# A change to a kernel

A Trainium2 kernel in raw Bass. Each change is traced through the code before it is run; then its result is given, and at the end why.

## The inputs

From the reference program:

~~~python
D_MODEL = 1024
BATCH = 1
SEQ = 1024
DEPTH = 1
DEC_BATCH = 8
DEC_SEQ = 4
PAST_LEN = 4096
PAGE_SIZE = 128
EPS = 1e-6
M_HEADS = 4
M_HD = 128
M_DIM = M_HEADS * M_HD
M_CONV = 4
M_CHUNK = 64
N_HEADS = 8
N_KV = 2
N_HPG = N_HEADS // N_KV
N_HD = 64
N_DIM = N_HEADS * N_HD
CMP_BLK = 32
SEL_BLK = 64
TOPK = 16
WINDOW = 512
SEL_QBLK = 64
WIN_QBLK = 128
FORCE_SCORE = 1e4
NB = 32
MAX_DIST = 1024
MEM_LEN = 256
X_HEADS = 4
X_HD = D_MODEL // X_HEADS
D_FF = 2816
F_CONV = 3
IN_SIZES = (M_DIM, M_DIM, M_HEADS, M_HEADS, M_DIM, N_DIM, 2 * N_KV * N_HD, 2 * N_KV * N_HD, 2 * N_KV * N_HD, 3 * N_HEADS, D_MODEL, D_MODEL)
IN_DIM = 3 * M_DIM + 2 * M_HEADS + N_DIM + 6 * N_KV * N_HD + 3 * N_HEADS + 2 * D_MODEL
kernel_name = 'hybrid_mlstm_nsa_decoder_step'
~~~

The reference program's inputs, by name, type and shape:

~~~text
x_prompt: float32 [1, 1024, 1024]
x_sample: float32 [8, 4, 1024]
mem_prompt: float32 [1, 256, 1024]
cache_nsa_kv: float32 [1, 320, 128, 4, 2, 64]
cache_win_kv: float32 [1, 8, 512, 2, 2, 64]
state_mlstm_C: float32 [1, 8, 4, 128, 128]
state_mlstm_n: float32 [1, 8, 4, 128]
state_mlstm_m: float32 [1, 8, 4]
state_mlstm_conv: float32 [1, 8, 3, 512]
state_ffn_conv: float32 [1, 8, 2, 2816]
cache_mem_kv: float32 [1, 8, 256, 2, 4, 256]
page_table: int32 [8, 32]
rel_bias: float32 [32, 8]
norms: float32 [1, 6, 1024]
w_in: float32 [1, 1024, 4896]
m_gate_b: float32 [1, 2, 4]
m_conv_w: float32 [1, 4, 512]
m_conv_b: float32 [1, 512]
m_wq: float32 [1, 4, 128, 128]
m_wk: float32 [1, 4, 128, 128]
m_norm: float32 [1, 4, 128]
cmp_w1: float32 [1, 2, 2048, 64]
cmp_w2: float32 [1, 2, 64, 64]
cmp_pe: float32 [1, 2, 32, 64]
w_up_m: float32 [1, 512, 1024]
w_up_n: float32 [1, 512, 1024]
w_out: float32 [1, 1024, 1024]
x_wq: float32 [1, 1024, 1024]
x_wkv: float32 [1, 1024, 2048]
x_wo: float32 [1, 1024, 1024]
f_wu: float32 [1, 1024, 2816]
f_wg: float32 [1, 1024, 2816]
f_wd: float32 [1, 2816, 1024]
f_conv_w: float32 [1, 3, 2816]
f_conv_b: float32 [1, 2816]
~~~

## The kernel

This version passes the check below. Parts that the changes do not touch are left out, as marked.

~~~python
from contextlib import ExitStack, contextmanager
import concourse.bass as bass
import numpy as np
from concourse import mybir
F32 = mybir.dt.float32
I32 = mybir.dt.int32
F32R = mybir.dt.float32r
ACT = mybir.ActivationFunctionType
ALU = mybir.AluOpType
AX = mybir.AxisListType
ds = bass.ds
P = 128
D = 1024
KD = D // P
TP = 1024
NTILE = TP // P
NSEQ, TS = 8, 4
NS = NSEQ * TS
T = TP + NS
NG = 3
GW = T // NG
EPS = 1e-6
MH, MD = 4, 128
NH, HD = 8, 64
NPAIR = NH // 2
# ... lines 26 to 29 left out
PAST, PAGE = 4096, 128
NPAGE = PAST // PAGE
# ... lines 32 to 37 left out
CMP_SCALE = float(HD) ** -0.5
# ... lines 39 to 61 left out
    def link(self, ins):
        self.n += 1
        ins.then_inc(self.sem, 1)
        self.eng.wait_ge(self.sem, self.base + self.n)
# ... lines 66 to 80 left out
    last = [n for n in numbers if n + 1 not in numbers]
# ... lines 82 to 84 left out
def stage(nc, name):
    mine, used = ExitStack(), []
    def sem(n):
        used.append(mine.enter_context(nc.semaphore(f"{name}_{n}")))
# ... lines 89 to 100 left out
def front(nc, A, K, consts, gains, pages, x, high, low, wlow, extra, ring, tokm, tokn, zm, zn, zhalf, hm, cw, gb, sm, psum):
# ... lines 102 to 115 left out
    with stage(nc, "front") as (ctx, sem):
# ... lines 117 to 121 left out
        names = ("consts_loaded", "gains_loaded", "pages_loaded", "cleared", "unit_set", "sq_ready", "sq_used", "x_high", "x_low", "w_high", "w_low",
                 "unit_done", "tile_ready", "drained", "mean_ready", "root_ready", "rstd_ready", "row_ready", "row_copied",
                 "normed", "spilled", "chunk_high", "chunk_low", "chunk_ready", "chunk_drained", "gates_loaded", "gate_steps",
                 "gate_exp", "gate_ln", "conv_steps", "conv_ready", "silu_done", "wqk_loaded")
        S = {m: sem(m) for m in names}
# ... lines 127 to 189 left out
                    last = nc.tensor.matmul(psum[:, SS, c:c + m], rstd[0:m, t:t + 1].to_broadcast([m, P]), K["ident"][0:m, 0:m],
                                            start=True, stop=True)
# ... lines 192 to 243 left out
        def _(act):
# ... lines 245 to 251 left out
            def drain(s):
# ... lines 253 to 261 left out
                nc.scalar.activation(dst, x, ACT.Copy, scale=rstd[0:m, t:t + 1]).then_inc(S["drained"], 1)
# ... lines 263 to 282 left out
            for k in range(KD):
# ... lines 284 to 287 left out
                nc.scalar.activation(high[:, k, :], x[:, k, :], ACT.Copy, scale=gains[:, 0, k:k + 1]).then_inc(S["x_high"], 1)
# ... lines 289 to 292 left out
            nc.scalar.activation(rstd[:, 0:NTILE], rstd[:, 0:NTILE], ACT.Sqrt).then_inc(S["root_ready"], 1)
            nc.scalar.activation(rstd[0:NS, NTILE:n], rstd[0:NS, NTILE:n], ACT.Sqrt).then_inc(S["root_ready"], 1)
# ... lines 295 to 319 left out
            for j in range(2, nchunk):
# ... lines 321 to 327 left out
                if 7 <= j < 7 + MH:
                    act.wait_ge(S["conv_ready"], j - 6)
                    nc.scalar.activation(hm[:, j - 7, 0:TP], hm[:, j - 7, 0:TP], ACT.Silu).then_inc(S["silu_done"], 1)
# ... lines 331 to 336 left out
        def _(ve):
# ... lines 338 to 346 left out
            def drain_chunk(j):
                ve.wait_ge(S["chunk_ready"], j + 1)
                dst = (zm[:, j, :] if j < 4 else zn[:, j - 4, :]).rearrange("p (g t) -> p g t", g=NG)
                scale = CMP_SCALE if 4 <= j < 4 + NPAIR else 1.0
# ... lines 351 to 363 left out
            nc.vector.tensor_scalar(rstd[:, 0:NTILE], psum[:, SS, 0:NTILE], 1.0 / D, EPS, ALU.mult, ALU.add).then_inc(S["mean_ready"], 1)
            nc.vector.tensor_scalar(rstd[0:NS, NTILE:n], psum[0:NS, SS, NTILE:n], 1.0 / D, EPS, ALU.mult, ALU.add).then_inc(S["mean_ready"], 1)
            ve.wait_ge(S["root_ready"], 2)
            nc.vector.reciprocal(rstd[:, 0:NTILE], rstd[:, 0:NTILE])
            nc.vector.reciprocal(rstd[0:NS, NTILE:n], rstd[0:NS, NTILE:n]).then_inc(S["rstd_ready"], 1)
# ... lines 369 to 391 left out
            def convolve(c):
# ... lines 393 to 400 left out
                ins.then_inc(S["conv_ready"], 1)
# ... lines 402 to 413 left out
def mlstm(nc, A, O, K, N, zm, zn, hm, cw, wqk, tokm, tokn, sm, pages, psum):
    lf, b, a = sm["lf"], sm["b"], sm["a"]
    n = NTILE + 1
    R = NTILE * MH
    with stage(nc, "mlstm") as (ctx, sem):
        sb = lambda n, s: ctx.enter_context(nc.sbuf_tensor(n, s, F32))
        qT, kt = sb("qT", [P, MH, TP]), sb("kt", [P, NTILE, MH, MD])
        assert nc.sbuf_base == N["kv_at"] + 4 * NPAGE * 2 * PAGE
        kT = sb("kT", [P, MH, TP])
# ... lines 423 to 427 left out
        rows = sb("rows", [R, 2, 64 + P])
        m1, lasts, mc = sb("m1", [P, R]), sb("lasts", [P, 2, R]), sb("mc", [P, n, MH])
        M, ML, ex = sb("M", [P, R]), sb("ML", [P, R]), sb("ex", [P, 4, R])
        den, ss, r2, fac = sb("den", [P, R]), sb("ss", [P, R]), sb("r2", [P, R]), sb("fac", [P, R])
        sq = sb("sqs", [P, MH, MD])
        assert nc.sbuf_base <= W1_AT
        names = ("loaded", "conv_kept", "staged", "conv_steps", "conv_ready", "silu_done", "steps", "cum_ready",
                 "og_scaled", "ones_set", "q_ready", "k_ready", "q_copied", "k_copied", "kt_ready", "kt_copied",
# ... lines 436 to 442 stand in the diff
        wide = lambda bank: psum[:, bank:bank + 2, :].rearrange("p b (h t) -> p (b h) t", h=2)[:, :, 0:MD + 1]
        row4 = lambda bank: psum[:, bank, :].rearrange("p (h t) -> p h t", h=MH)
        per_all = lambda v: v.unsqueeze(1).to_broadcast([P, MH, P])
        va = lambda i, h: tokm[:, i, C_V + h * (MD + 1):C_V + (h + 1) * (MD + 1)]
# ... lines 447 to 457 stand in the diff
        def pages_over_keys(eng, done):
            later = range(NPAGE // 2, NPAGE)
            page = page_numbers(nc, eng, pages, NPAGE // 2, NPAGE // 2, N["n_pool"])
            for i in range(NTILE):
                eng.wait_ge(S["kw_ready"], i + 1)
                for e in (2 * i, 2 * i + 1):
                    first_page(eng, later[e], page[e], done)
        def pages_over_queries(eng, some, done):
            page = page_numbers(nc, eng, pages, some[0], len(some), N["n_pool"])
            eng.wait_ge(S["inter_ready"], NTILE)
            for e, g in zip(some, page):
                first_page(eng, e, g, done)
        @block.sync
        def _(sp):
            sp.dma_start(xs[:, :, :, 0:3], A["m_state"]).then_inc(S["loaded"], 16)
            sp.dma_start(mnorm[:, :, :], A["m_norm"].partition_broadcast(P)).then_inc(S["loaded"], 16)
            sp.dma_start(O["p_mconv"], zm[:, :, TP - 3:TP]).then_inc(S["conv_kept"], 16)
            sp.dma_start(N["w1"][:, :, :, :], A["cmp_w1"]).then_inc(N["w1_ahead"], 16)
            sp.wait_ge(S["staged"], 4)
            sp.dma_start(O["s_mconv"], xs[:, :, :, TS:TS + 3]).then_inc(S["stored"], 16)
            sp.wait_ge(S["conv_kept"], 16)
            sp.dma_start(N["C"][:, :, :, :], A["s_C0"]).then_inc(N["C_ahead"], 16)
            sp.dma_start(O["zkv"], zn[:, 4:8, :]).then_inc(S["stored"], 16)
# ... lines 481 to 487 stand in the diff
            sp.dma_start(O["p_m"], mc[0:1, NTILE, :]).then_inc(S["stored"], 16)
            sp.wait_ge(S["stored"], 112)
        @block.gpsimd
        def _(pool):
# ... lines 492 to 494 left out
            def weigh_keys(i):
# ... lines 496 to 499 left out
                w = chunks(ex[:, WL, :])[:, i, :].unsqueeze(2).to_broadcast([P, MH, MD])
# ... lines 501 to 504 left out
            def gate(i):
                pool.wait_ge(S["og_scaled"], i + 1)
                pool.wait_ge(S["ss_ready"], i + 1)
                nc.gpsimd.tensor_tensor(chunk(num, i), chunk(num, i), tokm[:, i, C_OG:C_OG + 512].rearrange("p (h v) -> p h v", h=MH), ALU.mult
                                        ).then_inc(S["gated"], 1)
            def scale(i):
                nc.gpsimd.tensor_tensor(chunk(num, i), chunk(num, i), chunks(fac[:, :])[:, i, :].unsqueeze(2).to_broadcast([P, MH, MD]), ALU.mult
                                        ).then_inc(S["scaled_pool"], 1)
            weigh_keys(0)
            for i in range(1, NTILE):
                weigh_keys(i)
                scale_output_gate(i - 1)
                if i >= 3:
                    gate(i - 3)
# ... lines 519 to 530 stand in the diff
                for j, (ready, copied) in enumerate((("q_ready", "q_copied"), ("k_ready", "k_copied"))):
                    if h:
                        pe.wait_ge(S[copied], h)
                    for c in range(2):
                        last = nc.tensor.matmul(psum[:, 2 * j + c, :], wqk[:, j, h, :], hm[:, h, c * 512:(c + 1) * 512], start=True, stop=True)
                    last.then_inc(S[ready], 1)
            def turn_keys(h):
                pe.wait_ge(S["k_copied"], h + 1)
                for c in range(2):
                    if h:
                        pe.wait_ge(S["kt_copied"], 2 * h - 1 + c)
                    for i in range(4):
                        t = 4 * c + i
                        last = nc.tensor.transpose(psum[:, 4 + c, i * P:(i + 1) * P], kT[:, h, t * P:(t + 1) * P], K["ident"][:, :])
# ... lines 545 to 551 left out
                    last = nc.tensor.matmul(psum[:, 0, h * P:(h + 1) * P], K["ident"][0:R, r:r + 1].to_broadcast([R, P]), rows[:, 1, 64:64 + P],
                                            start=True, stop=True)
# ... lines 554 to 561 left out
            def update(i):
                pe.wait_ge(S["kw_ready"], i + 1)
                if i:
                    pe.wait_ge(S["C_ready"], i + 1)
                for h in range(MH):
                    last = nc.tensor.matmul(wide(2)[:, h, :], kw[:, i % 2, h, :], va(i, h), start=True, stop=True)
                last.then_inc(S["update_ready"], 1)
            def from_state(i):
                pe.wait_ge(S["C_ready"], i + 1)
                if i:
                    pe.wait_ge(S["num_ready"], i)
# ... lines 573 to 575 left out
            def from_chunk(i):
# ... lines 577 to 579 left out
                else:
                    pe.wait_ge(S["intra_copied"], 2 * i)
# ... lines 582 to 590 left out
            nc.tensor.transpose(psum[0:R, GATE, P:2 * P], a[:, 0:NTILE, :].rearrange("p t h -> p (t h)"), K["ident"][:, :]
                                ).then_inc(S["rows_ready"], 1)
# ... lines 593 to 597 left out
            nc.tensor.transpose(psum[:, GATE, 256:256 + R], rows[:, 0, 64:64 + P], K["ident"][0:R, 0:R]).then_inc(S["m1_ready"], 1)
# ... lines 599 to 601 left out
            nc.tensor.matmul(psum[:, GATE, 320:320 + R], K["last"][:, :], m1[:, :], start=True, stop=True)
            nc.tensor.matmul(psum[:, GATE, 320 + R:320 + 2 * R], K["last"][:, :], b[:, 0:NTILE, :].rearrange("p t h -> p (t h)"),
# ... lines 604 to 606 left out
            nc.tensor.transpose(psum[0:R, GATE, 384:384 + P], mc[:, 0:NTILE, :].rearrange("p i h -> p (i h)"), K["ident"][:, :]
# ... lines 608 to 612 left out
            for i in range(NTILE):
                from_chunk(i)
                update(i)
                if i + 2 < NTILE:
                    spread_maxima(i + 2)
                from_state(i)
                if i + 2 < NTILE:
                    scores(i + 2)
            pe.wait_ge(S["C_ready"], NTILE + 1)
# ... lines 622 to 638 stand in the diff
            def queries_keys(h):
                act.wait_ge(S["q_ready"], h + 1)
                nc.scalar.activation(qT[:, h, :].rearrange("p (c t) -> p c t", c=2), psum[:, 0:2, :], ACT.Copy).then_inc(S["q_copied"], 1)
                act.wait_ge(S["k_ready"], h + 1)
                nc.scalar.activation(kT[:, h, :].rearrange("p (c t) -> p c t", c=2), psum[:, 2:4, :], ACT.Copy, scale=MD ** -0.5
# ... lines 644 to 654 left out
            def copy_numerators(i):
                act.wait_ge(S["intra_ready"], i + 1)
                nc.scalar.activation(chunk(num, i), wide(6)[:, :, 0:MD], ACT.Copy).then_inc(S["intra_copied"], 1)
                nc.scalar.activation(den[:, MH * i:MH * (i + 1)], wide(6)[:, :, MD], ACT.Copy).then_inc(S["intra_copied"], 1)
            def squares(i):
                act.wait_ge(S["num_ready"], i + 1)
                if i:
                    act.wait_ge(S["ss_ready"], i)
                for h in range(MH):
# ... lines 664 to 669 stand in the diff
            queries_keys(2)
            turned_keys(1)
# ... lines 672 to 677 stand in the diff
            exponents(0)
            exponents(1)
            for i in range(NTILE):
# ... lines 681 to 695 stand in the diff
            def convolve_sample():
                for c in range(4):
                    nc.vector.tensor_copy(xs[:, c, :, 3:3 + TS], zm[:, c, TP:T].rearrange("p (b t) -> p b t", t=TS)).then_inc(S["staged"], 1)
                ve.wait_ge(S["staged"], 4)
                ve.wait_ge(S["loaded"], 32)
# ... lines 701 to 708 left out
                nc.vector.tensor_copy(hm[:, :, TP:T].rearrange("p c (b t) -> p c b t", t=TS), ys[:, :, :, :]).then_inc(S["conv_ready"], 1)
            def decays(i):
# ... lines 711 to 713 left out
                nc.vector.tensor_tensor(dec[:, i % 2, :, :], per_all(K["causal_t"][:, :]), row4(0), ALU.subtract).then_inc(S["dec_ready"], 1)
            def weigh_scores(i):
                ve.wait_ge(S["exp_done"], i + 1)
                ve.wait_ge(S["score_ready"], i + 1)
                nc.vector.tensor_tensor(dec[:, i % 2, :, :], dec[:, i % 2, :, :], row4(1), ALU.mult).then_inc(S["weighted"], 1)
            def next_state(i):
                ve.wait_ge(S["update_ready"], i + 1)
                ve.wait_ge(S["inter_ready"], i + 1)
                for h in range(MH):
                    r = MH * i + h
                    ins = nc.vector.scalar_tensor_tensor(out=C[:, h, :], in0=C[:, h, :], scalar=ex[:, SL, r:r + 1], in1=wide(2)[:, h, :],
                                                         op0=ALU.mult, op1=ALU.add)
                ins.then_inc(S["C_ready"], 1)
                ve.wait_ge(S["C_ready"], i + 2)
            def numerators(i):
                ve.wait_ge(S["intra_copied"], 2 * (i + 1))
                for h in range(MH):
                    r = MH * i + h
                    x, d = num[:, h, i * P:(i + 1) * P], den[:, r:r + 1]
                    nc.vector.scalar_tensor_tensor(out=d, in0=wide(4)[:, h, MD:MD + 1], scalar=ex[:, SC, r:r + 1], in1=d, op0=ALU.mult, op1=ALU.add)
                    ins = nc.vector.scalar_tensor_tensor(out=x, in0=wide(4)[:, h, 0:MD], scalar=ex[:, SC, r:r + 1], in1=x, op0=ALU.mult, op1=ALU.add)
                ins.then_inc(S["num_ready"], 1)
# ... lines 736 to 751 left out
            nc.vector.tensor_copy(m1[:, :], psum[:, GATE, 256:256 + R]).then_inc(S["m1_copied"], 1)
            ve.wait_ge(S["last_ready"], 1)
            car = Chain(ve, S["carried"])
            car.link(nc.vector.tensor_copy(lasts[:, :, :].rearrange("p k r -> p (k r)"), psum[:, GATE, 320:320 + 2 * R]))
# ... lines 756 to 761 left out
            nc.vector.tensor_tensor(rows[:, 1, 64:64 + P], rows[:, 0, 64:64 + P], psum[0:R, GATE, 384:384 + P], ALU.max).then_inc(S["mrows_ready"], 1)
            car.link(nc.vector.tensor_tensor(M[:, :], m1[:, :], before, ALU.max))
            nc.vector.tensor_tensor(ex[:, SC, :], before, M[:, :], ALU.subtract).then_inc(S["ex_ready"], 1)
            nc.vector.scalar_tensor_tensor(out=ex[:, EMT, :], in0=M[:, :], scalar=-1.0, in1=flat(b), op0=ALU.mult, op1=ALU.subtract).then_inc(S["ex_ready"], 1)
            nc.vector.tensor_tensor(ex[:, WL, :], flat(a), ML[:, :], ALU.subtract).then_inc(S["ex_ready"], 1)
            nc.vector.tensor_tensor(ex[:, SL, :], before, ML[:, :], ALU.subtract).then_inc(S["ex_ready"], 1)
            decays(0)
# ... lines 769 to 805 stand in the diff
NCMP = TP // CB
STRIPW, CSTRIPW, WSTRIPW = TP, NCMP + 4 * (NTILE - 1), WIN + P
def first_layer(nc, w1, psum, bank, at, width, kv, rows):
    for j in range(CB // 2):
        for g in range(2):
# ... lines 811 to 818 left out
def states_and_blocks(nc, A, O, K, N, zn, hm, tokm, sm, pages, ring, tile_at, spare, psum):
# ... lines 820 to 822 left out
    with stage(nc, "sab") as (ctx, sem):
# ... lines 824 to 852 left out
        num, sq = sb("num", [NS, MH, MD]), sb("sq", [NS, MH, MD])
# ... lines 854 to 856 left out
        sc, wl, sl, emt, r1, r2, nq = (sb(n, [NS, MH]) for n in ("sc", "wl", "sl", "emt", "r1", "r2", "nq"))
# ... lines 858 to 864 left out
        S = {n: sem(n) for n in names}
# ... lines 866 to 868 left out
        last = NTILE
        a, b = sm["a"][0:NS, last, :], sm["b"][0:NS, last, :]
        ones, ident = K["ones"], K["ident"]
# ... lines 872 to 889 left out
        def turn_pairs(copy, kv):
            for g in range(2):
                for odd in range(2):
                    copy(pairs[odd * HD:(odd + 1) * HD, kv, g, 0:NPR],
                         zn[g * HD:(g + 1) * HD, Q_KCMP - 4 + kv, odd:TP:2]).then_inc(S["turned_pairs"], 1)
# ... lines 895 to 924 left out
        def _(pe):
# ... lines 926 to 953 left out
                pe.wait_ge(S["w_loaded"], 16)
                nc.tensor.matmul(psum[:, 2, 0:NCMP], w2[:, 0, :], act_own[:, 0, :], start=True, stop=True)
                for r in range(0, P, NCMP):
                    mm = nc.tensor.matmul(psum[r:r + NCMP, 2, P:2 * P], act_own[:, 1, :], w2[:, 1, :], start=True, stop=True)
                mm.then_inc(S["own2_ready"], 1)
# ... lines 959 to 966 stand in the diff
                if n == 1:
                    pe.wait_ge(S["qk_copied"], 3)
                    pe.wait_ge(S["q_read"], 1)
                elif n == 2:
                    pe.wait_ge(S["act_ready"], kv + 1)
                elif n:
# ... lines 973 to 992 left out
            def from_state(heads):
                pe.wait_ge(N["C_ahead"], 16)
# ... lines 995 to 1017 left out
            def update(q):
                pe.wait_ge(S["masked_ready"], q + 1)
                if q == 0:
                    pe.wait_ge(S["num_read"], 1)
                if q >= 2:
                    pe.wait_ge(S["updated"], q - 1)
                for h in range(MH):
                    mm = nc.tensor.matmul(psum[:, 6 + q % 2, h * MD:(h + 1) * MD], kwm[:, q % 2, h * MD:(h + 1) * MD], va[:, h, 0:MD],
                                          start=True, stop=True)
                mm.then_inc(S["update_ready"], 1)
            def turn_out():
# ... lines 1029 to 1031 left out
                mm.then_inc(S["turned"], 1)
# ... lines 1033 to 1069 left out
        def _(act):
# ... lines 1071 to 1089 left out
            nc.scalar.activation(kT[:, :, :], heads(psum[:, 3, P:2 * P]), ACT.Copy, scale=k).then_inc(S["qk_copied"], 1)
            nc.scalar.activation(kw[:, :, :], heads(psum[0:NS, 4, :]), ACT.Copy, scale=k).then_inc(S["qk_copied"], 1)
# ... lines 1092 to 1108 left out
            for n in range(1, NSEQ):
# ... lines 1110 to 1114 left out
                if n == 2:
                    act.wait_ge(S["square_ready"], 1)
                    nc.scalar.activation(r1[:, :], r1[:, :], ACT.Sqrt).then_inc(S["root_ready"], 1)
# ... lines 1118 to 1120 left out
        def _(ve):
# ... lines 1122 to 1125 left out
            def blocks(n):
                ve.wait_ge(S["layer2_ready"], n + 1)
                nc.vector.tensor_copy(N["kc"][:, n, :], psum[:, 2, 0:NB])
                nc.vector.tensor_copy(N["vc"][:, n, :], psum[:, 2, P:2 * P]).then_inc(S["copied"], 1)
# ... lines 1130 to 1134 left out
            def update(q):
                ve.wait_ge(S["update_ready"], q + 1)
                if q + 2 < NSEQ:
                    mask(q + 2)
                ch.link(nc.vector.tensor_tensor(C[:, q, :, :], C[:, q, :, :], slb[:, q, :].unsqueeze(2).to_broadcast([P, MH, MD]), ALU.mult))
                nc.vector.tensor_tensor(C[:, q, :, :], C[:, q, :, :], heads(psum[:, 6 + q % 2, :]), ALU.add).then_inc(S["updated"], 1)
            nc.vector.memset(va[:, :, MD], 1.0)
            nc.vector.tensor_tensor(tmp[:, :, :], per_all(ident[0:NS, 0:NS]), per_head(a, NS), ALU.mult).then_inc(S["diag_a_ready"], 1)
# ... lines 1143 to 1178 left out
            nc.vector.tensor_copy(N["vcmp"], psum[:, 2, P:2 * P]).then_inc(S["copied"], 1)
# ... lines 1180 to 1192 left out
            signal(nc.vector.tensor_scalar(r1[:, :], r1[:, :], 1.0 / MD, EPS, ALU.mult, ALU.add), "square_ready")
# ... lines 1194 to 1199 left out
            for n in range(2, 6):
                blocks(n)
                update(2 * n - 4)
                if n == 2:
                    ve.wait_ge(S["root_ready"], 1)
# ... lines 1205 to 1209 left out
                if n == 4:
                    ve.wait_ge(S["turned"], 1)
# ... lines 1212 to 1218 left out
    last = list(x.ap[-1])
# ... lines 1220 to 1231 left out
    after = dict(zip(gaps, own))
# ... lines 1233 to 1241 left out
def sparse_attention(nc, A, O, K, N, zn, hm, tokn, gates, pages, on, ring, tile_at, hm_at, cmp_at, psum):
    items = sparse_items()
    at = {x: u for u, x in enumerate(items)}
    U = len(items)
# ... lines 1246 to 1250 left out
    CMPK, WINK, NK = CHUNKS, CHUNKS + 1, CHUNKS + 2
# ... lines 1252 to 1280 left out
    scaled = [u for u in range(U) if items[u][0] in (CMP, SEL, SLIDE)]
# ... lines 1282 to 1287 left out
        return sum(1 for v in range(u) if items[v][0] == SLIDE)
    with stage(nc, "nsa") as (ctx, sem):
# ... lines 1290 to 1314 left out
        wt, fac, least, tot = sb("wt", [P, 2, NK]), sb("fac", [P, 2, NK]), sb("least", [P, 2]), sb("tot", [P, 2])
# ... lines 1316 to 1320 left out
        S = {n: sem(n) for n in names}
# ... lines 1322 to 1327 left out
        chunk = lambda m: items[chunk_items[m]]
# ... lines 1329 to 1347 left out
        def _(sp):
# ... lines 1349 to 1363 left out
            sp.dma_start(A["hm_spill"], hm).then_inc(S["hm_kept"], 16)
            load_chunk(0)
            load_strip(1)
            for u in range(U):
# ... lines 1368 to 1376 left out
                if br == PAGES:
# ... lines 1378 to 1380 left out
                    elif m % 2 == 0:
                        slot_free(sp, m)
                        sp.dma_start(hm, A["hm_spill"]).then_inc(S["hm_back"], 16)
# ... lines 1384 to 1386 left out
        def _(pool):
            def other_strips(p):
# ... lines 1389 to 1392 left out
                nc.gpsimd.tensor_tensor(wstrip[:, p % 2, :, 0:P], backwards(strip(p)[:, :, WIN:WSTRIPW]),
                                        K["wmask"].unsqueeze(1).to_broadcast([P, 2, P]), ALU.add).then_inc(S["wstrip_ready"], 1)
# ... lines 1395 to 1409 left out
        def _(pe):
# ... lines 1411 to 1476 left out
            def turn(u, some):
# ... lines 1478 to 1480 left out
                if some == FIRST:
# ... lines 1482 to 1485 left out
                    else:
                        pe.wait_ge(S["scaled"], scaled_nth[u] + 1)
# ... lines 1488 to 1495 left out
                            last = nc.tensor.transpose(out[:, (2 * s + 1) * P:(2 * s + 2) * P], spc[:, s, :], K["ident"][:, :])
# ... lines 1497 to 1502 left out
                                last = nc.tensor.transpose(out[:, j * P:(j + 1) * P], x[:, j * P:(j + 1) * P], K["ident"][:, :])
                        else:
                            last = nc.tensor.transpose(out[0:NS, 0:P], x[:, CH:CH + NS], K["ident"][:, :])
# ... lines 1506 to 1512 left out
                            last = nc.tensor.transpose(out[:, c:c + P], src, K["ident"][:, :])
                    last.then_inc(S["turn_ready"], 1)
            def between_tiles(u):
# ... lines 1516 to 1520 left out
                if br == CLOSE:
                    pe.wait_ge(S["acc_ready"], s + 1)
                    nc.tensor.transpose(psum[:, bank, P:2 * P], acc[:, :], K["ident"][:, :]).then_inc(S["between_ready"], 1)
# ... lines 1524 to 1533 left out
                m, tail = chunk_of[u], has_tail(u)
# ... lines 1535 to 1641 left out
        def _(ve):
# ... lines 1643 to 1686 left out
            def page_logits(u):
# ... lines 1688 to 1691 left out
                tail = has_tail(u)
# ... lines 1693 to 1741 left out
            def block_factors(u):
# ... lines 1743 to 1746 left out
                nc.vector.reciprocal(cs[:, :, :], cs[:, :, :]).then_inc(S["cmp_steps"], 1)
# ... lines 1748 to 1751 left out
                nc.vector.tensor_tensor(pc[:, :, :, :], pc[:, :, :, :], cs[:, :, :].unsqueeze(3).to_broadcast([P, 2, NTILE, NCMP]),
                                        ALU.mult).then_inc(S["scaled"], 1)
            def factors(u):
# ... lines 1755 to 1766 left out
                nc.vector.reciprocal(rs[:, b, :], sums[:, b, :]).then_inc(S["inverted"], 1)
# ... lines 1768 to 1866 left out
def merge(nc, A, h, high, low, hm, on, x_half, gated, dst_high, dst_low, over, ring, acc):
# ... lines 1868 to 1870 left out
    with stage(nc, "merge") as (ctx, sem):
# ... lines 1872 to 1874 left out
        sg = ctx.enter_context(nc.sbuf_tensor("mg_gate", [P, T], F32))
# ... lines 1876 to 1879 left out
        S = {n: sem(n) for n in names}
# ... lines 1881 to 1976 left out
        def _(ve):
# ... lines 1978 to 1989 left out
            for u, (r, i) in enumerate(units):
# ... lines 1991 to 1994 left out
                gate = gated[:, i, :] if r == 0 else sg[:, :]
# ... lines 1996 to 2005 left out
def out_and_query(nc, A, K, gains, high, low, y, x, x_low, qx, half, mem, mem_halves, key_high, key_low, ring, psum):
# ... lines 2007 to 2015 left out
    with stage(nc, "oq") as (ctx, sem):
# ... lines 2017 to 2025 left out
        S = {m: sem(m) for m in names}
# ... lines 2027 to 2127 left out
        def _(act):
# ... lines 2129 to 2145 left out
            def root(g):
                act.wait_ge(S["mean_ready"], g + 1)
                r = rstd[0:TW, 0, NT * g:NT * (g + 1)]
                nc.scalar.activation(r, r, ACT.Sqrt).then_inc(S["root_ready"], 1)
# ... lines 2150 to 2222 left out
        def _(ve):
# ... lines 2224 to 2250 left out
            def scale(g):
                ve.wait_ge(S["spread_ready"], g + 1)
                ve.wait_ge(S["y_copied"], NG * 4 + 4 * (g + 1))
                r = psum[:, SUM[0], 64:64 + GW].unsqueeze(1).to_broadcast([P, 4, GW])
                for c in (slice(0, 4), slice(4, 8)):
                    nc.vector.tensor_tensor(y[:, c, col(g)], y[:, c, col(g)], r, ALU.mult).then_inc(S["scaled"], 1)
# ... lines 2257 to 2342 left out
        S = {n: sem(n) for n in names}
# ... lines 2344 to 2412 left out
def cross(nc, A, O, K, qx, mk, mv, kv, qz, vo, ox, ring, psum):
    units = [(i, h) for i in range(NTILE) for h in range(XH)]
    U = len(units)
# ... lines 2416 to 2418 left out
    with stage(nc, "x") as (ctx, sem):
# ... lines 2420 to 2422 left out
        sp_, spt = sb("sp", [P, MEM]), sb("spt", [P, 2, P])
# ... lines 2424 to 2427 left out
        S = {n: sem(n) for n in names}
# ... lines 2429 to 2466 left out
                    last = nc.tensor.transpose(psum[:, 2 + u % 2, m * P:(m + 1) * P], p[:, u % NPB, m * P:(m + 1) * P], K["ident"][:, :])
# ... lines 2468 to 2493 left out
                    last = nc.tensor.transpose(psum[:, 6, m * P:(m + 1) * P], sp_[:, m * P:(m + 1) * P], K["ident"][:, :])
# ... lines 2495 to 2511 left out
                    last = nc.tensor.transpose(psum[:, 6 + half, c * P:(c + 1) * P], vo[:, a, (4 * half + c) * P:(4 * half + c + 1) * P], K["ident"][:, :])
# ... lines 2513 to 2561 left out
        def _(ve):
# ... lines 2563 to 2566 left out
            def scale(u):
                s = sums[:, u % NPB:u % NPB + 1]
                ve.wait_ge(S["exp_ready"], u + 1)
                nc.vector.reciprocal(s, s).then_inc(S["inverted"], 1)
                ve.wait_ge(S["inverted"], u + 1)
                nc.vector.tensor_scalar(p[:, u % NPB, :], p[:, u % NPB, :], s, None, ALU.mult).then_inc(S["probs_ready"], 1)
# ... lines 2573 to 2597 left out
            for n in range(-3, U + 1):
# ... lines 2599 to 2609 left out
                if n == KEYS_AT[1] + 2:
                    ve.wait_ge(S["s_exp"], 1)
                    nc.vector.reciprocal(ssum[:, :], ssum[:, :]).then_inc(S["s_inv"], 1)
# ... lines 2613 to 2618 left out
def feed_forward(nc, A, O, K, gains, ox, high, low, x, y, mid, mid_low, small, extra, spare, ring, tile_at, psum):
# ... lines 2620 to 2634 left out
    count = {}
# ... lines 2636 to 2638 left out
        count[v] = seen[kind(v[0])]
# ... lines 2640 to 2644 left out
    with stage(nc, "ff") as (ctx, sem):
# ... lines 2646 to 2674 left out
        S = {m: sem(m) for m in names}
# ... lines 2676 to 2686 left out
        def wait_drained(eng, v):
            if kind(v[0]) == "a":
                eng.wait_ge(S["y_copied"], count[v])
                eng.wait_ge(S["sq_ready"], count[v])
            else:
                eng.wait_ge(S[{"up": "u_stored", "gate": "mid_stored", "down": "y_added"}[kind(v[0])]], count[v])
# ... lines 2693 to 2727 left out
        def _(pe):
# ... lines 2729 to 2763 left out
            def sums(g):
                pe.wait_ge(S["sq_added"], 9 + 4 * (g + 1))
                if g:
                    pe.wait_ge(S["scaled"], 2 * g)
# ... lines 2768 to 2813 left out
        def _(act):
# ... lines 2815 to 2824 left out
            def drain(u, g):
                n = count[(u, g)] - 1
                wait_step(act, u, g)
                nc.scalar.activation(y[:, u, col(g)], bank((u, g)), ACT.Copy, scale=gains[:, 3, u:u + 1]).then_inc(S["y_copied"], 1)
# ... lines 2829 to 2835 left out
            def root(g):
                act.wait_ge(S["mean_ready"], g + 1)
                r = rstd[0:TW, 0, NT * g:NT * (g + 1)]
                nc.scalar.activation(r, r, ACT.Sqrt).then_inc(S["root_ready"], 1)
            def root2(g):
                act.wait_ge(S["mean2_ready"], g + 1)
                r = rstd[0:TW, 1, NT * g:NT * (g + 1)]
                nc.scalar.activation(r, r, ACT.Sqrt).then_inc(S["root2_ready"], 1)
            def root3(g):
                act.wait_ge(S["mean3_ready"], g + 1)
                r = rstd[0:TW, 2, NT * g:NT * (g + 1)]
                nc.scalar.activation(r, r, ACT.Sqrt).then_inc(S["root3_ready"], 1)
# ... lines 2848 to 2850 left out
            def halves(g, j):
# ... lines 2852 to 2854 left out
                for c in (2 * p, 2 * p + 1):
                    nc.scalar.activation(high[:, c, col(g)], x[:, c, col(g)], ACT.Copy, scale=gains[:, 4, c:c + 1]).then_inc(S["high_ready"], 1)
            def store(g):
                act.dma_start(A["x_spill"][:, :, col(g)], x[:, :, col(g)]).then_inc(x_stored[g], 16)
            def gelu(i, g):
                act.wait_ge(S["conv_ready"], count[(UP(i), g)])
# ... lines 2861 to 2875 left out
            def square(f, g):
                v = (FIN + f, g)
                act.wait_ge(S["y_added"], count[v])
# ... lines 2879 to 2887 left out
                nc.scalar.activation(src, src, ACT.Copy, scale=gains[:, 5, f:f + 1]).then_inc(S["y_gained"], 1)
# ... lines 2889 to 2984 left out
        def _(ve):
# ... lines 2986 to 2999 left out
            def mean_of(at_bank, n, g, ready, done):
                ve.wait_ge(S[ready], g + 1)
                c = slice(NT * g, NT * (g + 1))
                nc.vector.tensor_scalar(rstd[0:TW, n, c], psum[0:TW, at_bank, c], 1.0 / D, EPS, ALU.mult, ALU.add).then_inc(S[done], 1)
            def factor_of(n, g, ready, done):
                ve.wait_ge(S[ready], g + 1)
                r = rstd[0:TW, n, NT * g:NT * (g + 1)]
                nc.vector.reciprocal(r, r).then_inc(S[done], 1)
# ... lines 3008 to 3015 left out
            def scale(g):
                ve.wait_ge(S["spread_ready"], g + 1)
                ve.wait_ge(S["y_copied"], NG * 4 + 4 * (g + 1))
                r = psum[:, SUM, 64:64 + GW].unsqueeze(1).to_broadcast([P, 4, GW])
                for c in (slice(0, 4), slice(4, 8)):
                    nc.vector.tensor_tensor(y[:, c, col(g)], y[:, c, col(g)], r, ALU.mult).then_inc(S["scaled"], 1)
            def add(g):
                ve.wait_ge(S["scaled"], 2 * g + 2)
# ... lines 3024 to 3037 left out
            def convolve(i, g):
# ... lines 3039 to 3044 left out
                ve.wait_ge(S["u_stored"], count[v])
                a, b = g * GW, min((g + 1) * GW, TP)
                if g == NG - 1:
                    nc.vector.tensor_copy(us[:, :, 0:2], state[:, i, :, :])
                    nc.vector.tensor_copy(us[:, :, 2:2 + TS], u[:, TP:T].rearrange("p (b t) -> p b t", t=TS))
                    nc.vector.tensor_copy(pstate[:, i, :], u[:, TP - 2:TP]).then_inc(S["states_kept"], 1)
# ... lines 3051 to 3054 left out
                for k in (1, 0):
# ... lines 3056 to 3059 left out
                    if g < NG - 1 and k == 0:
                        ins.then_inc(S["conv_ready"], 1)
# ... lines 3062 to 3066 left out
                if g == NG - 1:
                    nc.vector.tensor_copy(cv[:, TP:T].rearrange("p (b t) -> p b t", t=TS), cs[:, :, :]).then_inc(S["conv_ready"], 1)
            def factors(i, g):
                ve.wait_ge(S["gelu_ready"], count[(UP(i), g)])
                c = cv_of(i)[:, col(g)]
                nc.vector.tensor_tensor(c, c, row[:, g, :], ALU.mult).then_inc(S["factored"], 1)
            def gate(i, g):
                v = (GATE(i), g)
                wait_step(ve, *v)
                ve.wait_ge(S["factored"], count[v])
                if i < 2:
                    ve.wait_ge(x_stored[g], 16)
                nc.vector.tensor_tensor(mid[:, i, col(g)], bank(v), cv_of(i)[:, col(g)], ALU.mult).then_inc(S["mid_stored"], 1)
# ... lines 3080 to 3236 left out
def build(nc, A, O):
    with ExitStack() as ctx:
        K, place = {}, {}
# ... lines 3240 to 3245 left out
        psum = ctx.enter_context(nc.psum_tensor("psum", [P, 8, 512], F32))
# ... lines 3247 to 3251 left out
        pages = ctx.enter_context(nc.sbuf_tensor("pages", [1, NSEQ * NPAGE], I32))
        low = sb("low", [P, KD, T])
        hm, zm = low[:, 0:4, :], low[:, 4:8, :]
        x = low
        late = ctx.enter_context(ExitStack())
# ... lines 3257 to 3259 left out
        early = ctx.enter_context(ExitStack())
# ... lines 3261 to 3264 left out
        with ExitStack() as c:
            high = c.enter_context(nc.sbuf_tensor("h_high", [P, KD, T], F32R))
            low_h = c.enter_context(nc.sbuf_tensor("h_low", [P, KD, T], F32R))
            extra = c.enter_context(nc.sbuf_tensor("tok_half", [P, 2, 2, 512], F32R))
            front(nc, A, K, consts, gains, pages, zn, high, low_h, over("in_half", "low", [P, 8, 2, 512]), extra, ring, tokm, tokn, zm, zn, over("zn_half", "zn", [P, KD, T]), hm, cw, gb, sm, psum)
# ... lines 3270 to 3276 stand in the diff
            mlstm(nc, A, O, K, N, zm, zn, hm, cw, heads_weights(ring), tokm, tokn, sm, pages, psum)
            N.update(block_views(tile_at("blocks", [P, BLOCKS_W], place["tokm"])))
            states_and_blocks(nc, A, O, K, N, zn, hm, tokm, sm, pages, ring, tile_at,
                              (place["tokm"] + 4 * BLOCKS_W, place["tokm"] + 4 * NTILE * (C_OG + 512)), psum)
        early.close()
        with ExitStack() as c:
            sb("blocks_kept", [P, BLOCKS_W], c)
            assert place["blocks_kept"] == place["tokm"]
            sparse_attention(nc, A, O, K, N, zn, hm, tokn, branch_gates, pages, zm, ring, tile_at, place["low"], place["zn"] + 4 * 4 * T, psum)
        late.close()
        m_low = ctx.enter_context(nc.sbuf_tensor("merged_low", [P, KD, T], F32R))
        m_high = ctx.enter_context(nc.sbuf_tensor("merged_high", [P, KD, T], F32R))
        h = sb("h_again", [P, KD, T])
        h_low = over("h_again_low", "h_again", [P, KD, T])
        high = ctx.enter_context(nc.sbuf_tensor("x_half_high", [P, KD, T], F32R))
# ... lines 3292 to 3350 left out
def lay_out(v):
# ... lines 3352 to 3399 left out
    tail = qd[:, None] - (np.arange(NS) % TS)[None, :]
# ... lines 3401 to 3432 left out
OUTS = {"y": (P, KD, T), "p_mconv": (P, 4, 3), "s_mconv": (P, 4, NSEQ, 3), "p_C": (P, MH, MD), "p_n": (P, MH),
        "p_m": (1, MH), "s_C": (P, NSEQ, MH, MD), "s_n": (NSEQ, MH, MD), "s_m": (NSEQ, MH), "winp": (NSEQ, P, 2, WIN),
        "mk": (P, KD, MEM), "mv": (P, 2, D), "p_fconv": (P, KF, 2), "s_fconv": (P, KF, NSEQ, 2), "zkv": (P, 4, T), "tkv": (P, NTILE + 1, 2 * P)}
def kernel(**inputs):
# ... lines 3437 to 3447 left out
    R = {n: r["out_" + n] for n in OUTS}
# ... lines 3449 to 3457 left out
    return tuple(fix(a) for a in (
        y[None, :TP], y[TP:].reshape(NSEQ, TS, D),
        rows[None, None, :TP], wnew[None, None, TP - WIN:TP],
        R["p_C"].transpose(1, 0, 2)[None, None], R["p_n"].T[None, None], R["p_m"][None],
        R["p_mconv"].transpose(2, 1, 0).reshape(1, 1, 3, MH * MD), R["p_fconv"].transpose(2, 1, 0).reshape(1, 1, 2, DFF),
        mkv.reshape(1, 1, MEM, 2, XH, D // XH),
# ... lines 3464 to 3466 left out
~~~

## The check

Each version is built for the chip and then run in the instruction-level simulator with its race detector on. The run must end, and the outputs must be finite and agree with the reference within bounds. A version can fail by a data race, a semaphore race, a deadlock, NaN or inf, wrong values, a read of memory that it has not written, or a refusal by the build. The simulator fills memory that was never written with NaN and refuses most reads of bytes that still belong to an earlier tile. The race detector takes semaphore waits and drains, with what follows from them, as order. Queue order serves between TensorE's matmuls and transposes, except in the row-tile case below; on another engine it does not order a compute instruction's write after an earlier compute instruction's read, whatever the distance. It also counts as data races, when nothing orders them, two engines on one PSUM bank and 32-partition quadrant, reads included; two matmuls from different row tiles of one tiling mode into one bank and quadrant; and two Pool instructions in which different Q7 cores both read or both write the same 16 partitions, the cores being counted from each operand's start partition. A wait on an engine's compute instruction covers its earlier compute instructions. Most reads of SBUF or PSUM bytes last written under another tensor's name are refused, padding included.

## Change 1, to the kernel above

~~~diff
--- before.py
+++ after.py
@@ -436,7 +436,7 @@
                  "rows_ready", "run_steps", "m1_ready", "m1_copied", "last_ready", "carried", "mct_ready", "mrows_ready",
                  "ex_ready", "weights_ready", "mb_ready", "dec_ready", "exp_done", "score_ready", "weighted", "kw_ready", "update_ready",
                  "inter_ready", "intra_ready", "C_ready", "num_ready", "ss_ready", "tail", "square_ready", "root_ready",
-                 "intra_copied", "gated", "factors_ready", "scaled", "scaled_pool", "turned", "h_stored", "h_stored_ve", "C_turned", "finished",
+                 "intra_copied", "gated", "factors_ready", "scaled", "scaled_pool", "turned", "h_stored", "C_turned", "finished",
                  "stored")
         S = {n: sem(n) for n in names}
         block = ctx.enter_context(nc.Block())
@@ -447,11 +447,11 @@
         chunks = lambda v: v.rearrange("p (i h) -> p i h", h=MH)
         SC, EMT, WL, SL = range(4)
         GATE, LASTS, ROWS = 7, 7, 7
-        POOL_SCALES, VE_STORES = (2, 5, 7), (3, 5, 7)
-        out_bank = lambda i: (0, 1, 4, 5)[i % 4]
-        count = lambda some, i: sum(1 for j in some if j <= i)
-        rest = lambda some: tuple(i for i in range(NTILE) if i not in some)
+        POOL_SCALES, VE_SCALES, LATE = (0, 1, 2, 3), (4, 5, 6), NTILE - 1
+        OUT_ORDER = (0, 4, 1, 5, 2, 6, 3, 7)
+        out_bank = lambda n: (0, 1, 6, 7)[n % 4]
         chunk = lambda x, i: x[:, :, i * P:(i + 1) * P]
+        EARLY_ROWS, LATE_ROWS = slice(0, MH * LATE), slice(MH * LATE, R)
         num = kT
         def first_page(eng, e, g, done):
             eng.dma_start(N["kv"][:, e, :], A["pool"][ds(g, 1), :, 0:2 * PAGE].rearrange("a p x -> (a p) x")).then_inc(done, 16)
@@ -481,7 +481,7 @@
             sp.dma_start(O["tkv"], tokn[:, :, 0:2 * P]).then_inc(S["stored"], 16)
             sp.dma_start(O["winp"], A["winp"]).then_inc(S["stored"], 16)
             pages_over_keys(sp, N["kv_ahead"])
-            pages_over_queries(sp, range(0, NPAGE // 4), N["kv_ahead"])
+            pages_over_queries(sp, range(0, NPAGE // 2), N["kv_ahead"])
             sp.wait_ge(S["finished"], 2)
             sp.dma_start(O["p_C"], Ct[:, :, :]).then_inc(S["stored"], 16)
             sp.dma_start(O["p_n"], cn[:, :]).then_inc(S["stored"], 16)
@@ -519,12 +519,12 @@
             scale_output_gate(NTILE - 1)
             gate(NTILE - 3)
             gate(NTILE - 2)
-            pages_over_queries(pool, range(NPAGE // 4, NPAGE // 2), N["kv_ahead_soft"])
-            gate(NTILE - 1)
             pool.wait_ge(S["factors_ready"], 1)
-            pool.wait_ge(S["gated"], NTILE)
             for i in POOL_SCALES:
+                pool.wait_ge(S["gated"], i + 1)
                 scale(i)
+                if i == 2:
+                    gate(NTILE - 1)
         @block.tensor
         def _(pe):
             def project_head(h):
@@ -622,17 +622,16 @@
             for h in range(MH):
                 last = nc.tensor.transpose(psum[:, 2, h * P:(h + 1) * P], C[:, h, 0:MD], K["ident"][:, :])
             last.then_inc(S["C_turned"], 1)
-            for i in range(NTILE):
+            pe.wait_ge(S["intra_copied"], 2 * NTILE)
+            for n, i in enumerate(OUT_ORDER):
                 if i in POOL_SCALES:
-                    pe.wait_ge(S["scaled_pool"], count(POOL_SCALES, i))
+                    pe.wait_ge(S["scaled_pool"], i + 1)
                 else:
-                    pe.wait_ge(S["scaled"], count(rest(POOL_SCALES), i))
-                if i >= 4 and i - 4 in VE_STORES:
-                    pe.wait_ge(S["h_stored_ve"], count(VE_STORES, i - 4))
-                elif i >= 4:
-                    pe.wait_ge(S["h_stored"], count(rest(VE_STORES), i - 4))
+                    pe.wait_ge(S["scaled"], i - VE_SCALES[0] + 1)
+                if n >= 4:
+                    pe.wait_ge(S["h_stored"], n - 3)
                 for h in range(MH):
-                    last = nc.tensor.transpose(psum[:, out_bank(i), h * P:(h + 1) * P], num[:, h, i * P:(i + 1) * P], K["ident"][:, :])
+                    last = nc.tensor.transpose(psum[:, out_bank(n), h * P:(h + 1) * P], num[:, h, i * P:(i + 1) * P], K["ident"][:, :])
                 last.then_inc(S["turned"], 1)
         @block.scalar
         def _(act):
@@ -664,6 +663,13 @@
                     r = MH * i + h
                     ins = nc.scalar.activation(sq[:, h, :], num[:, h, i * P:(i + 1) * P], ACT.Square, accum_out=ss[:, r:r + 1])
                 ins.then_inc(S["ss_ready"], 1)
+            def root(n, r):
+                act.wait_ge(S["square_ready"], n + 1)
+                nc.scalar.activation(fac[:, r], fac[:, r], ACT.Sqrt).then_inc(S["root_ready"], 1)
+            def store_turned(n):
+                i = OUT_ORDER[n]
+                act.wait_ge(S["turned"], n + 1)
+                nc.scalar.activation(chunk(hm, i), row4(out_bank(n)), ACT.Copy).then_inc(S["h_stored"], 1)
             queries_keys(0)
             queries_keys(1)
             turned_keys(0)
@@ -672,6 +678,8 @@
             queries_keys(3)
             turned_keys(2)
             turned_keys(3)
+            act.wait_ge(S["conv_ready"], 1)
+            nc.scalar.activation(hm[:, :, TP:T], hm[:, :, TP:T], ACT.Silu).then_inc(S["silu_done"], 1)
             act.wait_ge(S["ex_ready"], 4)
             nc.scalar.activation(ex[:, :, :].rearrange("p k r -> p (k r)"), ex[:, :, :].rearrange("p k r -> p (k r)"), ACT.Exp
                                  ).then_inc(S["weights_ready"], 1)
@@ -681,15 +689,14 @@
                 copy_numerators(i)
                 if i + 2 < NTILE:
                     exponents(i + 2)
+                if i == LATE:
+                    root(0, EARLY_ROWS)
                 squares(i)
-                if i + 3 == NTILE:
-                    act.wait_ge(S["conv_ready"], 1)
-                    nc.scalar.activation(hm[:, :, TP:T], hm[:, :, TP:T], ACT.Silu).then_inc(S["silu_done"], 1)
-            act.wait_ge(S["square_ready"], 1)
-            nc.scalar.activation(fac[:, :], fac[:, :], ACT.Sqrt).then_inc(S["root_ready"], 1)
-            for i in rest(VE_STORES):
-                act.wait_ge(S["turned"], i + 1)
-                nc.scalar.activation(chunk(hm, i), row4(out_bank(i)), ACT.Copy).then_inc(S["h_stored"], 1)
+            store_turned(0)
+            store_turned(1)
+            root(1, LATE_ROWS)
+            for n in range(2, NTILE):
+                store_turned(n)
         @block.vector
         def _(ve):
             ch, conv, run, tail = (Chain(ve, S[k]) for k in ("steps", "conv_steps", "run_steps", "tail"))
@@ -769,37 +776,45 @@
             weigh_scores(0)
             decays(1)
             ve.wait_ge(S["weights_ready"], 1)
-            for i in range(NTILE):
-                if i + 1 < NTILE:
-                    weigh_scores(i + 1)
+            def row_squares(i, r):
+                ve.wait_ge(S["num_ready"], i + 1)
+                tail.link(nc.vector.scalar_tensor_tensor(out=r2[:, r], in0=den[:, r], scalar=-1.0, in1=den[:, r], op0=ALU.mult, op1=ALU.max))
+                tail.link(nc.vector.tensor_tensor(r2[:, r], r2[:, r], ex[:, EMT, r], ALU.max))
+                tail.link(nc.vector.reciprocal(r2[:, r], r2[:, r]))
+                ve.wait_ge(S["ss_ready"], i + 1)
+                tail.link(nc.vector.tensor_tensor(fac[:, r], ss[:, r], r2[:, r], ALU.mult))
+                tail.link(nc.vector.tensor_tensor(fac[:, r], fac[:, r], r2[:, r], ALU.mult))
+                nc.vector.tensor_scalar(fac[:, r], fac[:, r], 1.0 / MD, EPS, ALU.mult, ALU.add).then_inc(S["square_ready"], 1)
+            def row_factors(n, r):
+                ve.wait_ge(S["root_ready"], n + 1)
+                tail.link(nc.vector.reciprocal(fac[:, r], fac[:, r]))
+                nc.vector.tensor_tensor(fac[:, r], fac[:, r], r2[:, r], ALU.mult).then_inc(S["factors_ready"], 1)
+                ve.wait_ge(S["factors_ready"], n + 1)
+            def scale(i):
+                ve.wait_ge(S["gated"], i + 1)
+                nc.vector.tensor_tensor(chunk(num, i), chunk(num, i), chunks(fac[:, :])[:, i, :].unsqueeze(2).to_broadcast([P, MH, MD]), ALU.mult
+                                        ).then_inc(S["scaled"], 1)
+            for i in range(LATE):
+                weigh_scores(i + 1)
                 if i + 2 < NTILE:
                     decays(i + 2)
                 next_state(i)
                 numerators(i)
+            row_squares(LATE - 1, EARLY_ROWS)
+            next_state(LATE)
+            row_factors(0, EARLY_ROWS)
+            numerators(LATE)
             fin = Chain(ve, S["finished"])
             fin.link(nc.vector.tensor_copy(cn[:, :], C[:, :, MD]))
-            tail.link(nc.vector.scalar_tensor_tensor(out=r2[:, :], in0=den[:, :], scalar=-1.0, in1=den[:, :], op0=ALU.mult, op1=ALU.max))
-            tail.link(nc.vector.tensor_tensor(r2[:, :], r2[:, :], ex[:, EMT, :], ALU.max))
-            tail.link(nc.vector.reciprocal(r2[:, :], r2[:, :]))
-            ve.wait_ge(S["ss_ready"], NTILE)
-            tail.link(nc.vector.tensor_tensor(fac[:, :], ss[:, :], r2[:, :], ALU.mult))
-            tail.link(nc.vector.tensor_tensor(fac[:, :], fac[:, :], r2[:, :], ALU.mult))
-            nc.vector.tensor_scalar(fac[:, :], fac[:, :], 1.0 / MD, EPS, ALU.mult, ALU.add).then_inc(S["square_ready"], 1)
+            scale(VE_SCALES[0])
+            row_squares(LATE, LATE_ROWS)
+            scale(VE_SCALES[1])
+            row_factors(1, LATE_ROWS)
             ve.wait_ge(S["C_turned"], 1)
             fin.link(nc.vector.tensor_copy(Ct[:, :, :], row4(2)))
-            ve.wait_ge(S["root_ready"], 1)
-            tail.link(nc.vector.reciprocal(fac[:, :], fac[:, :]))
-            nc.vector.tensor_tensor(fac[:, :], fac[:, :], r2[:, :], ALU.mult).then_inc(S["factors_ready"], 1)
-            ve.wait_ge(S["factors_ready"], 1)
-            for i in rest(POOL_SCALES):
-                ve.wait_ge(S["gated"], i + 1)
-                nc.vector.tensor_tensor(chunk(num, i), chunk(num, i), chunks(fac[:, :])[:, i, :].unsqueeze(2).to_broadcast([P, MH, MD]), ALU.mult
-                                        ).then_inc(S["scaled"], 1)
-            for i in VE_STORES:
-                ve.wait_ge(S["turned"], i + 1)
-                nc.vector.tensor_copy(chunk(hm, i), row4(out_bank(i))).then_inc(S["h_stored_ve"], 1)
-            ve.wait_ge(S["h_stored_ve"], len(VE_STORES))
-            ve.wait_ge(S["h_stored"], len(rest(VE_STORES)))
+            scale(VE_SCALES[2])
+            scale(LATE)
+            ve.wait_ge(S["h_stored"], NTILE)
             fin.link(nc.vector.memset(sq[:, 0, 0:1], 0.0))
 BRANCHES = CMP, SEL, SLIDE = range(3)
 BIASW = TP + P
@@ -959,8 +974,7 @@
             def first(n, kv):
                 if kv == 0 and n == 0:
                     pe.wait_ge(N["w1_ahead"], 16)
-                    pe.wait_ge(N["kv_ahead"], 16 * (NPAGE // 2 + NPAGE // 4))
-                    pe.wait_ge(N["kv_ahead_soft"], 16 * NPAGE // 4)
+                    pe.wait_ge(N["kv_ahead"], 16 * NPAGE)
                 elif kv == 0:
                     pe.wait_ge(loaded[n % 2], 16 * pages_before(n, hard))
                     pe.wait_ge(loaded_soft[n % 2], 16 * pages_before(n, soft))
@@ -3270,7 +3284,7 @@
         with ExitStack() as c:
             N = {"n_pool": A["pool"].shape[0],
                  "soft": {n: ctx.enter_context(nc.semaphore(n)) for n in ("c0", "c1", "n0", "n1")}}
-            N.update({n: ctx.enter_context(nc.semaphore(n)) for n in ("w1_ahead", "C_ahead", "kv_ahead", "kv_ahead_soft")})
+            N.update({n: ctx.enter_context(nc.semaphore(n)) for n in ("w1_ahead", "C_ahead", "kv_ahead")})
             tile_at = lambda name, shape, at: nc.alloc_sbuf_tensor_at(name, shape, F32, offset=at)
             N.update(kv_at=nc.sbuf_base, kv=tile_at("first_pages", [P, NPAGE, 2 * PAGE], nc.sbuf_base),
                      w1=tile_at("block_w1", [P, 2, CB // 2, HD], W1_AT), C=tile_at("sample_C", [P, NSEQ, MH, MD], place["low"] + 4 * 4 * T))
~~~

### Trace

1. Hunks in order.
   - Names: `h_stored_ve` goes.
   - Constants: `POOL_SCALES` is (0,1,2,3), `VE_SCALES` is (4,5,6), `LATE` is 7. `OUT_ORDER` is (0,4,1,5,2,6,3,7), and `out_bank` now gives banks 0, 1, 6, 7. `EARLY_ROWS` is 0:28 and `LATE_ROWS` 28:32. `count` and `rest` go.
   - Sync: all 16 query pages on SP under `kv_ahead`.
   - Pool: no page DMAs; `scale` for 0..3, with `gate(7)` after `scale(2)`.
   - PE: a wait on `intra_copied` 16, then turning in the new order.
   - ACT: `root`, `store_turned`; the sample Silu comes earlier; all eight stores on ACT.
   - VE: squares, roots and factors in two row ranges; scales 4..7; no stores.
   - `first`: one wait on `kv_ahead`. `build`: `kv_ahead_soft` goes.

2. Names. Do removed names survive? No printed line uses `rest`, `count(`, `h_stored_ve` or `kv_ahead_soft` after the change; omitted lines cannot be checked. The new loops make `n` local in the PE and ACT bodies, while the outer `n` is NTILE+1. The printed PE and ACT lines of mlstm use `n` only in these loops and helper parameters. No failure is visible.

3. Page DMAs. SP issues 16 pages over keys and 16 over queries, each adding 16, so `kv_ahead` reaches 512. The reader waits `16 * NPAGE` = 512, the full total, so partial counts from concurrent DMAs do not matter. A page is 256 fp32 = 1 KiB; pages 0..15 fill 16 KiB, which is the size of `qT` (4*1024*4 bytes). `pages_over_queries` waits `inter_ready` 8, the end of `from_state(7)` on PE, as Pool did before. `page_numbers` now takes 16 numbers for this call on SP; the same function with 16 is already called on SP in `pages_over_keys`. Its body is left out. `stored` still gets seven DMAs, 112.

4. Silu moved. ACT now waits `conv_ready` 1 before `ex_ready` 4. Does VE reach `convolve_sample` without needing ACT's later work? Everything on VE from `weigh_scores(0)` on is printed in the diff and holds no call to it, so the call lies before, and VE's path to `ex_ready` 4 never depended on an ACT instruction after that old wait. The new wait is met no later than `ex_ready` 4. Silu touches `hm[:, :, TP:T]`; `project_head` reads only columns 0..1023. This closes.

5. VE and ACT around the last chunk. The VE loop runs i = 0..6. At i=0: `weigh_scores(1)`, `decays(2)`, `next_state(0)`, `numerators(0)`. At i=5: `decays(7)`. At i=6: `weigh_scores(7)`, no decays, `next_state(6)`, `numerators(6)`. `row_squares(6, 0:28)` waits `num_ready` 7 (its own) and `ss_ready` 7, from ACT `squares(6)`, which needs `num_ready` 7 and ACT's own `ss_ready` 6. It raises `square_ready` to 1.
   ACT at i=7 does `copy_numerators(7)`, waiting `intra_ready` 8. PE's `from_chunk(7)` needs earlier copies (`intra_copied` 14) and, plausibly, the weighted scores of chunk 7, both available. Then `root(0)` and `squares(7)`, which waits `num_ready` 8.
   VE does `next_state(7)` (`update_ready` 8, `inter_ready` 8; PE needs `C_ready` 8 and `num_ready` 7, both past), then `row_factors(0)` on `root_ready` 1, then `numerators(7)` on `intra_copied` 16. No instruction waits on a later one; no cycle.

6. Overlapping bytes of the row tensors. While VE reads `den[:, 0:28]`, ACT writes `den[:, 28:32]`; in `ss` too the columns are disjoint. `fac[:, 0:28]` goes VE, ACT root, VE, each through `square_ready` or `root_ready`. Pool reads `fac` columns 0:16 after `factors_ready` 1, while VE and ACT later write only 28:32. VE `scale(4)` reads 16:20, `scale(6)` 24:28; `scale(7)` reads 28:32 after `row_factors(1)` waits `factors_ready` 2. Same-engine read-after-write steps inside `row_squares` are linked through `tail`, as the Trainium skill (VectorE: DVE Perf Modes) requires a semaphore there. Every column that `root` reads was written first.

7. Pool. Gates 0..4 in the loop, 5 and 6 after it (`ss_ready` 7), then `factors_ready` 1. `scale(0)` waits `gated` 1, `scale(1)` 2, `scale(2)` 3; `gate(7)` waits `ss_ready` 8; `scale(3)` waits `gated` 4. `ss_ready` 8 needs `numerators(7)`, which VE reaches with no wait on these scales. Each chunk's gate and scale are separated by `gated`, and `gated` is raised in chunk order 0..7. SBUF operands only, all 128 partitions on each.

8. Tail cycle. ACT after `squares(7)`: store 0, store 1, `root(1)`, stores 2..7. Store 0 needs chunk 0, `scaled_pool` 1. Store 1 needs chunk 4, `scaled` 1: VE `scale(4)`, which precedes `row_squares(7)` and waits only `gated` 5. So stores 0 and 1 do not need `root(1)`. `row_squares(7)` needs `ss_ready` 8, already raised by ACT, and gives `square_ready` 2. `root(1)` gives `root_ready` 2, VE `row_factors(1)`, then `C_turned` (PE raised it before any turn), `scale(6)`, `scale(7)`.
   PE: n=2 chunk 1, `scaled_pool` 2; n=3 chunk 5, `scaled` 2 (`scale(5)` before `row_factors(1)`); n=4 chunk 2, `scaled_pool` 3, `h_stored` 1; n=5 chunk 6, `scaled` 3, `h_stored` 2; n=6 chunk 3, `scaled_pool` 4, `h_stored` 3; n=7 chunk 7, `scaled` 4, `h_stored` 4. VE raises `scaled` in order 4,5,6,7, so counts match chunks. No deadlock.

9. PSUM banks. Bank 0's last VE reader is `decays(7)`, bank 1's is `weigh_scores(7)`; both precede `next_state(7)`, and PE waits `C_ready` 9 before any turn. Banks 6 and 7 are read by `copy_numerators(7)`; `pe.wait_ge(S["intra_copied"], 2 * NTILE)` is both copies of all eight chunks. Does a turn meet `numerators(7)`, which may still run when chunk 0 is turned? It reads `wide(4)`, banks 4 and 5, no longer output banks. Bank 2 holds turned `C`, read into `Ct` after `C_turned`; nothing reuses it here. Reuse at n=4 of bank 0 waits store 0, n=5 of bank 1 store 1, n=6 of bank 6 store 2, n=7 of bank 7 store 3. Clean.

10. Values and end. Stores put turn n into `chunk(hm, OUT_ORDER[n])`, matching PE's chunk. Each `num` chunk is gated, scaled once (Pool 0..3, VE 4..7) and turned after that. `scale(3)` after `gate(7)` touches another chunk. The final memset of `sq` follows `h_stored` 8, and ACT's squares come earlier on that queue, so the wait covers them. `finished` reaches 2 with `cn` and `Ct`, as SP expects.

11. Weighing. No fault is found in the printed lines. The riskiest new access is in the turns into banks 6 and 7; it is closed by the `intra_copied` wait of 16. What remains is the unseen `page_numbers` on SP and omitted uses of removed names. The forecast is a pass.

Verdict before the run: it passes the check (chance of passing: 87 in 100).

### Result

The version passed the check. It also gave the right result on a Trainium2 chip.

## Why change 1 passed

A near version failed with a data race:

~~~text
RaceCondition: Single-core race (core 0)
READ(den) without proper synchronization with prior op WRITE(den) which is DVE instruction #243, but this READ is only synchronized with DVE instructions through #242.
Prior Instruction I-3367 : DVE TensorScalarPtr wait:S[mlstm_intra_copied]>=14 out=[dt.float32@den_set+24:[[32, 128], [1, 1]]] in=[dt.float32@psum_set+2176:[[4096, 128], [1, 1]], dt.float32@ex_set+24:[[128, 128], [1, 1]], dt.float32@den_set+24:[[32, 128], [1, 1]]] op0=AluOpType.mult reverse0=False op1=AluOpType.add reverse1=False apply_transpose=False is_tensor_scalar_addr=False is_scalar_tensor_tensor=True is_tensor_tensor_scan=False negate_second_output=False 
[cut]
~~~

From that version to this one:

~~~diff
--- before.py
+++ after.py
@@ -778,4 +778,5 @@
             ve.wait_ge(S["weights_ready"], 1)
             def row_squares(i, r):
+                ve.wait_ge(S["num_ready"], i + 1)
                 tail.link(nc.vector.scalar_tensor_tensor(out=r2[:, r], in0=den[:, r], scalar=-1.0, in1=den[:, r], op0=ALU.mult, op1=ALU.max))
                 tail.link(nc.vector.tensor_tensor(r2[:, r], r2[:, r], ex[:, EMT, r], ALU.max))
~~~

The easiest place to break is the first row batch. VE now calls `row_squares(LATE - 1, EARLY_ROWS)` directly after `numerators(6)`, which writes `den` columns 24 to 27, and its first instruction reads `den[:, r]` for columns 0 to 27. The line that keeps it right is `ve.wait_ge(S["num_ready"], i + 1)`, here 7. `num_ready` is raised by the last instruction of `numerators(6)`, and the check says a wait on an engine's compute instruction covers its earlier compute instructions.

The near version differs by that line alone. Its message names a write of `den` at element 24, which is MH * 6, head 0 of chunk 6, after a wait for `intra_copied` 14 = 2 * 7. That is the first `den` write of `numerators(6)`, #243. Order reached only #242, likely through the `C_ready` wait that ends `next_state(6)`. The reader is the first instruction of `row_squares`: it is the only one there that reads `den`, and the wait added before it ends the race.

The rule is in the message and in the Trainium skill (VectorE: DVE Perf Modes): VectorE queue order does not make a same-engine read-after-write safe.

In the earlier kernel `fin.link(nc.vector.tensor_copy(cn[:, :], C[:, :, MD]))` stood between the numerators and the `den` read, and its wait covered them. It still stands before the late batch, but not before the early one. The near version on a chip: not run.

The trace in hindsight. The forecast was right, but the deciding line was only half used. Step 5 quoted "`num_ready` 7 (its own)" to rule out a cycle, not as the order between VE's `den` writes and read. Step 6 said the steps "inside `row_squares` are linked through `tail`", which leaves out the first `den` read: its producer is `numerators`, and `num_ready` orders it. Step 11 ranked the turns into banks 6 and 7 as riskiest, and the near run points to `den` instead.

No step that bears on the verdict is false; step 1 lists the roots under VE, but `root` runs on ACT. Recounted: 512 for `kv_ahead`, 112 for `stored`, `intra_copied` 16, `C_ready` 9. Steps 2, 3, 4 and 5 rested partly on left-out lines (names, `page_numbers`, the call of `convolve_sample`, `from_chunk`); the pass settles these for the check.

To carry over. When a VectorE reduction tail is split and its first batch is moved directly behind the VectorE loop that writes its inputs, check that a semaphore wait covers the last writer, because an instruction that used to stand between with its own wait may have supplied that order.
